# A change to a kernel

A Trainium2 kernel in Tile. Each change is traced through the code before it is run; then its result is given, and at the end why.

## The inputs

From the reference program:

~~~python
D_MODEL = 1024
BATCH = 1
SEQ = 256
DEPTH = 2
HEAD_DIM = 64
BLOCK = 128
RMS_EPS = 1e-6
SWA_Q_HEADS = 8
SWA_KV_HEADS = 2
SWA_WINDOW = 128
FOX_HEADS = 8
SSM_EXPAND = 2
SSM_D_INNER = SSM_EXPAND * D_MODEL
SSM_HEAD_DIM = 64
SSM_HEADS = SSM_D_INNER // SSM_HEAD_DIM
SSM_GROUPS = 4
SSM_STATE = 128
SSM_CONV = 4
SSM_CHUNK = 128
D_FF = 2816
N_ATTN_LAYERS = (DEPTH + 1) // 2
N_SSM_LAYERS = DEPTH // 2
SWA_Q_W = SWA_Q_HEADS * HEAD_DIM
SWA_KV_W = SWA_KV_HEADS * HEAD_DIM
FOX_W = FOX_HEADS * HEAD_DIM
ATTN_SPLITS = np.cumsum([SWA_Q_W, SWA_KV_W, SWA_KV_W, FOX_W, FOX_W, FOX_W]).tolist()
ATTN_IN_W = SWA_Q_W + 2 * SWA_KV_W + 3 * FOX_W + FOX_HEADS
ATTN_OUT_W = SWA_Q_W + FOX_W
SSM_BC_W = SSM_GROUPS * SSM_STATE
SSM_CONV_W = SSM_D_INNER + 2 * SSM_BC_W
SSM_IN_W = SSM_D_INNER + SSM_CONV_W + SSM_HEADS
kernel_name = "hybrid_swa_fox_mamba2_macaron"
_first_inputs = setup_inputs
_narrow_inputs = setup_inputs
~~~

The reference program's inputs, by name, type and shape:

~~~text
x: float32 [1, 256, 1024]
ffn1_norm: float32 [2, 1024]
ffn1_w_gate: float32 [2, 1024, 2816]
ffn1_w_up: float32 [2, 1024, 2816]
ffn1_w_down: float32 [2, 2816, 1024]
mix_norm: float32 [2, 1024]
ffn2_norm: float32 [2, 1024]
ffn2_w_gate: float32 [2, 1024, 2816]
ffn2_w_up: float32 [2, 1024, 2816]
ffn2_w_down: float32 [2, 2816, 1024]
attn_w_in: float32 [1, 1024, 2312]
attn_forget_bias: float32 [1, 8]
swa_q_norm: float32 [1, 64]
swa_k_norm: float32 [1, 64]
swa_sinks: float32 [1, 8]
fox_q_norm: float32 [1, 64]
fox_k_norm: float32 [1, 64]
attn_w_out: float32 [1, 1024, 1024]
ssm_w_in: float32 [1, 1024, 5152]
ssm_conv_w: float32 [1, 4, 3072]
ssm_conv_b: float32 [1, 3072]
ssm_dt_bias: float32 [1, 32]
ssm_a_log: float32 [1, 32]
ssm_d_skip: float32 [1, 32]
ssm_norm: float32 [1, 2048]
ssm_w_out: float32 [1, 2048, 1024]
~~~

## The kernel

This version passes the check below.

~~~python
from contextlib import ExitStack
import concourse.bass as bass
import concourse.tile as tile
from concourse import mybir
from concourse.masks import make_identity
from concourse._compat import with_exitstack
F32 = mybir.dt.float32
F32R = mybir.dt.float32r
AF = mybir.ActivationFunctionType
ALU = mybir.AluOpType
AX = mybir.AxisListType
P = 128
S = 256
D = 1024
KT = D // P
DFF = 2816
NFT = DFF // P
HD = 64
EPS = 1e-6
BIG = 1.0e30
NB = 8
RAW = 4
PF = 3
TAIL = 4
L_N0, L_N1 = 6.5, 4.0
HIGH = 300
WARM = 6
CONV = 100
L_HEAD, L_FG, L_SM, L_PT = 7.0, 20.0, 5.0, 2.5
L_DT, L_GATE, L_S0, L_S1, L_S2, L_S3, L_SD = 12.0, 9.0, 3.0, 5.0, 1.0, 2.0, 6.0
WIN = 3
QNX = 0
QFX = 0
QAX = 0
QSX = 0
QGX = 0
TLS = False
L_F1, L_F2 = 0.0, 0.0
NCL = 16
SEGB = 1
C_FL = 0
C_DT = C_FL + KT * 32
C_CW = C_DT + KT * 32
C_CB = C_CW + 24 * 4
C_QA = C_CB + 24
C_KA = C_QA + 1
C_QF = C_KA + 1
C_KF = C_QF + 1
C_FB = C_KF + 1
C_DB = C_FB + 1
C_AL = C_DB + 1
NSM = C_AL + 1
class Weights:
    def __init__(self, nc, raw, hl, src):
        self.nc, self.raw, self.hl, self.src = nc, raw, hl, src
        self.n = src.shape[0]
        self.loaded = self.split = self.next = self.freed = 0
        self.raws, self.parts = {}, {}
    def load(self, upto):
        while self.loaded < min(upto, self.n):
            t = self.raw.tile([P, 1024], F32, tag="raw", name="raw")
            if self.loaded:
                self.nc.sync.dma_start(t, self.src[self.loaded])
            self.raws[self.loaded] = t
            self.loaded += 1
    def ahead(self, upto):
        upto = min(upto, self.freed + NB, self.n)
        while self.split < upto:
            u = self.split
            self.load(u + RAW)
            w = self.raws.pop(u)
            hi = self.hl.tile([P, 1024], F32R, tag="hi", name="hi")
            lo = self.hl.tile([P, 1024], F32R, tag="lo", name="lo")
            n = 1024 if u > 1 else 512 if u else 256
            for c in range(0, 1024, n):
                cs = slice(c, c + n)
                self.nc.scalar.copy(hi[:, cs], w[:, cs])
                self.nc.vector.tensor_tensor(lo[:, cs], w[:, cs], hi[:, cs].bitcast(F32), ALU.subtract)
            self.parts[u] = (hi, lo)
            self.split += 1
    def take(self):
        u = self.next
        self.next += 1
        self.ahead(u + 1 + PF)
        assert u < self.split
        return self.parts.pop(u)
    def free(self, n=1):
        self.freed += n
@with_exitstack
def tile_trunk(ctx, tc, x, wp, sm, gains, ssm_norm, sinks, dskip, out):
    nc = tc.nc
    QN, QF, QA, QS, QG = ((nc.sync, nc.scalar, nc.gpsimd)[q] for q in (QNX, QFX, QAX, QSX, QGX))
    V, A, G, T = nc.vector, nc.scalar, nc.gpsimd, nc.tensor
    cp = ctx.enter_context(tc.tile_pool(name="cp", bufs=1))
    raw = ctx.enter_context(tc.tile_pool(name="rawp", bufs=RAW))
    hl = ctx.enter_context(tc.tile_pool(name="hlp", bufs=NB))
    st = ctx.enter_context(tc.tile_pool(name="stp", bufs=4))
    ps = ctx.enter_context(tc.tile_pool(name="psp", bufs=4, space=bass.MemoryType.PSUM))
    pt = ctx.enter_context(tc.tile_pool(name="ptp", bufs=2, space=bass.MemoryType.PSUM))
    pb_ = ctx.enter_context(tc.tile_pool(name="pbp", bufs=2, space=bass.MemoryType.PSUM))
    dr = ctx.enter_context(tc.tile_pool(name="drp", bufs=1, space=bass.MemoryType.DRAM))
    def bank():
        return ps.tile([P, 512], F32, tag="mm", name="mm")
    def sbank():
        return pb_.tile([P, 512], F32, tag="sb", name="sb")
    def tbank():
        return pt.tile([P, 512], F32, tag="tp", name="tp")
    h = cp.tile([P, KT, S], F32, name="h")
    gn = cp.tile([P, 6 * KT], F32, name="gn")
    smt = cp.tile([P, NSM], F32, name="smt")
    W = Weights(nc, raw, hl, wp)
    nc.sync.dma_start(gn, gains)
    W.load(1)
    for a in ((h[:, 0:1, :], x[:, 0:1, :]), (W.raws[0][:, 0:512], wp[0, :, 0:512]),
              (h[:, 1:2, :], x[:, 1:2, :]), (h[:, 2:4, :], x[:, 2:4, :]),
              (W.raws[0][:, 512:], wp[0, :, 512:]), (h[:, 4:6, :], x[:, 4:6, :]),
              (h[:, 6:8, :], x[:, 6:8, :])):
        nc.sync.dma_start(*a)
    ident = cp.tile([P, P], F32, name="ident")
    make_identity(nc, ident)
    mhalf = cp.tile([P, 8], F32, name="mhalf")
    V.memset(mhalf, -0.5)
    one2 = cp.tile([P, 2], F32, name="one2")
    V.memset(one2, 1.0)
    A.activation(one2, one2, AF.Copy)
    xh = cp.tile([P, KT, S], F32R, name="xh")
    xl = cp.tile([P, KT, S], F32R, name="xl")
    bg, due, deps = [], {}, {}
    now = [0.0]
    def step(g):
        try:
            due[g] = now[0] + (next(g) or 0.0)
        except StopIteration:
            if g in bg:
                bg.remove(g)
    def post(*gens, delay=0.0, after=()):
        for g in gens:
            due[g] = now[0] + delay
            deps[g] = after
            bg.append(g)
    def tick(dt):
        now[0] += dt
        ready = [g for g in bg if not any(d in bg for d in deps[g])]
        for g in ready[:WIN]:
            if due[g] <= now[0]:
                step(g)
    def need(*gens):
        for g in gens:
            if g in bg:
                need(*deps[g])
            while g in bg:
                step(g)
    def split_evac(dh, dl, src):
        i = A.copy(dh, src)
        V.tensor_tensor(dl, src, dh.bitcast(F32), ALU.subtract)
        return i
    def rstd_of(ssq, n, add=None):
        r = st.tile([P, n], F32, tag="rstd", name="rstd")
        if add is None:
            G.tensor_scalar(r, ssq, EPS, None, ALU.add)
        else:
            G.tensor_scalar(r, ssq, add, EPS, ALU.add, ALU.add)
        G.tensor_tensor(r, r, mhalf[:, 0:n], ALU.pow)
        return r
    sqa = cp.tile([P, 512], F32, name="sqa")
    rn = {}
    def refresh(b, norm, sq=True):
        for k in (2 * b, 2 * b + 1):
            g = gn[:, norm * KT + k : norm * KT + k + 1]
            i = A.activation(xh[:, k, :], h[:, k, :], AF.Copy, scale=g)
            V.scalar_tensor_tensor(xl[:, k, :], h[:, k, :], g, xh[:, k, :].bitcast(F32),
                                   ALU.mult, ALU.subtract)
        if sq:
            squares(b)
        return i
    def squares(b):
        q = sqa if b == 0 else cp.tile([P, 512], F32, tag="sq", name="sqb", bufs=2)
        A.activation(q, h[:, 2 * b : 2 * b + 2, :].rearrange("p k c -> p (k c)"), AF.Square,
                     scale=1.0 / 32.0)
        if b:
            G.tensor_tensor(sqa, sqa, q, ALU.add)
        if b == 3:
            G.tensor_tensor(sqa[:, 0:S], sqa[:, 0:S], sqa[:, S : 2 * S], ALU.add)
    def norm_job():
        b = tbank()
        for t in range(2):
            for e in range(2):
                c = t * P + e * 64
                T.matmul(b[e * 64 : e * 64 + 64, 2 * t : 2 * t + 2], sqa[:, c : c + 64], one2,
                         start=True, stop=True)
        with tc.high_priority(offset=HIGH):
            r = st.tile([P, 2], F32, tag="rn", name="rn")
            V.tensor_scalar(r, b[:, 0:4:2], EPS, None, ALU.add)
            G.tensor_tensor(r, r, mhalf[:, 0:2], ALU.pow)
            scr = dr.tile([1, S], F32, tag="scr_n", name="scr_n", bufs=2)
            QN.dma_start(scr.rearrange("o (t p) -> p (o t)", t=2), r)
            rB = cp.tile([P, S], F32, tag="rB", name="rB", bufs=2)
            QN.dma_start(rB, scr.partition_broadcast(P)[:, 0, :])
        rn[0], rn[1] = r, rB
        yield
    def post_norm():
        j = norm_job()
        post(j, delay=L_N0)
        return j
    def rb2():
        return rn[1][:, None, :].broadcast_to([P, 2, S])
    def pairs(acc):
        return acc.rearrange("p (k c) -> p k c", k=2)
    def mm_a(acc, sh, sl_, wh, wl, start, stop):
        T.matmul(acc, sh, wh, start=start, stop=False)
        T.matmul(acc, sh, wl, start=False, stop=False)
        T.matmul(acc, sl_, wh, start=False, stop=stop)
    def mm_b(acc, wh, wl, mh, ml, start, stop):
        T.matmul(acc, wh, mh, start=start, stop=False)
        T.matmul(acc, wh, ml, start=False, stop=False)
        T.matmul(acc, wl, mh, start=False, stop=stop)
    def chunk(nk=2, nu=4):
        accs = [bank(), bank()]
        n = 1024 // nk
        for j in range(nu):
            wh, wl = W.take()
            for t in range(2):
                ts_ = slice(t * P, (t + 1) * P)
                for i in range(nk):
                    k = j * nk + i
                    ws = slice(i * n, (i + 1) * n)
                    mm_a(accs[t][:, 0:n], xh[:, k, ts_], xl[:, k, ts_], wh[:, ws], wl[:, ws],
                         k == 0, k == KT - 1)
                tick(1.3)
            W.free()
        return accs
    def pair_t(first=False):
        acc = bank()
        us = [None, None]
        runs = [(0, 0, 6), (1, 0, 6), (0, 6, 8), (1, 6, 8)] if first else [(0, 0, 8), (1, 0, 8)]
        for q, k0, k1 in runs:
            if us[q] is None:
                us[q] = W.take()
            wh, wl = us[q]
            for k in range(k0, k1):
                ks = slice(k * P, (k + 1) * P)
                mm_b(acc[:, q * S : (q + 1) * S], wh[:, ks], wl[:, ks], xh[:, k, :], xl[:, k, :],
                     (q, k) == (0, 0), (q, k) == (1, KT - 1))
                if k % 2:
                    tick(0.65)
            if k1 == KT:
                W.free()
        return acc
    def proj_out(order, hi_of, lo_of, scale, norm, before=None):
        accs = [bank() for _ in range(4)]
        n = len(order)
        def mm(u, i, b):
            k = order[i]
            for e in range(2):
                c = slice((2 * b + e) * P, (2 * b + e + 1) * P)
                mm_b(accs[b][:, e * S : (e + 1) * S], u[0][:, c], u[1][:, c], hi_of(k), lo_of(k),
                     i == 0 and e == 0, i == n - 1 and e == 1)
            tick(0.65)
        for i in range(n - TAIL):
            if before is not None:
                before(i)
            u = W.take()
            for b in range(4):
                mm(u, i, b)
            W.free()
        if before is not None:
            for i in range(n - TAIL, n):
                before(i)
        us = [W.take() for _ in range(TAIL)]
        for b in range(4):
            for q, i in enumerate(range(n - TAIL, n)):
                mm(us[q], i, b)
                if b == 3:
                    W.free()
            with tc.high_priority(offset=HIGH):
                for e in range(2 if norm is None and b == 3 else 1):
                    ks = slice(2 * b + e, 2 * b + e + 1) if norm is None and b == 3 else slice(2 * b, 2 * b + 2)
                    hv = h[:, ks, :].rearrange("p k c -> p (k c)")
                    w = hv.shape[1]
                    V.scalar_tensor_tensor(hv, accs[b][:, e * S : e * S + w], scale, hv,
                                           ALU.mult, ALU.add)
                    if norm is None:
                        nc.sync.dma_start(out[:, ks, :], h[:, ks, :])
                if norm is not None:
                    refresh(b, norm)
        return None if norm is None else post_norm()
    def ffn(nj, norm):
        with tc.tile_pool(name="ffp", bufs=1, reuse_waits="tile") as fp:
            hth = fp.tile([P, NFT, S], F32R, name="hth")
            htl = fp.tile([P, NFT, S], F32R, name="htl")
            for f in range(0, NFT, 2):
                g_ = pair_t(f == 0)
                u_ = pair_t()
                if f == 0:
                    need(nj)
                s_ = fp.tile([P, 512], F32, tag="sil", name="sil", bufs=2)
                V.tensor_tensor(pairs(s_), pairs(g_), rb2(), ALU.mult)
                A.activation(s_, s_, AF.Silu)
                hf_ = fp.tile([P, 512], F32, tag="hf", name="hf", bufs=2)
                V.tensor_tensor(pairs(hf_), pairs(u_), rb2(), ALU.mult)
                V.tensor_tensor(hf_, hf_, s_, ALU.mult)
                split_evac(hth[:, f : f + 2, :], htl[:, f : f + 2, :], pairs(hf_))
                if f == 10 and norm == 1:
                    nc.sync.dma_start(smt, sm)
            return proj_out(list(range(NFT)), lambda k: hth[:, k, :], lambda k: htl[:, k, :],
                            0.5, norm)
    def split_small(pool, c0, n, tag, bufs):
        a = pool.tile([P, 2, n], F32R, tag=tag, name="wsm", bufs=bufs)
        A.copy(a[:, 0, :], smt[:, c0 : c0 + n])
        V.tensor_tensor(a[:, 1, :], smt[:, c0 : c0 + n], a[:, 0, :].bitcast(F32), ALU.subtract)
        return a[:, 0, :], a[:, 1, :]
    def small_proj(w2):
        acc = bank()
        o = acc[0:32, 0:S]
        wh, wl = w2
        for k in range(KT):
            ksl = slice(k * 32, (k + 1) * 32)
            T.matmul(o, wh[:, ksl], xh[:, k, :], start=(k == 0), stop=False)
            T.matmul(o, wh[:, ksl], xl[:, k, :], start=False, stop=False)
            T.matmul(o, wl[:, ksl], xh[:, k, :], start=False, stop=(k == KT - 1))
        return o
    def log1p_exp(q, xb):
        l, e, u = q
        A.activation(e, xb, AF.Abs)
        i = A.activation(e, e, AF.Exp, scale=-1.0)
        V.tensor_scalar(u, e, 1.0, None, ALU.add)
        A.activation(l, u, AF.Ln)
        V.scalar_tensor_tensor(e, u, 1.0, e, ALU.subtract, ALU.subtract)
        V.reciprocal(u, u)
        V.tensor_tensor(e, e, u, ALU.mult)
        V.tensor_tensor(l, l, e, ALU.subtract)
        return i
    def attention(nj, norm):
        with ExitStack() as es:
            ap = es.enter_context(tc.tile_pool(name="atp", bufs=1, reuse_waits="tile"))
            kfT = ap.tile([P, 4, S], F32, name="kfT")
            qfT = ap.tile([P, 4, S], F32, name="qfT")
            qaT = ap.tile([P, 4, S], F32, name="qaT")
            kaT = ap.tile([P, 2, S], F32, name="kaT")
            vf = ap.tile([P, 2, 512], F32, name="vf")
            va = ap.tile([P, 2, P], F32, name="va")
            oh = ap.tile([P, 8, S], F32R, name="oh")
            ol = ap.tile([P, 8, S], F32R, name="ol")
            fbc = ap.tile([P, 8, S], F32, name="fbc")
            nb0 = ap.tile([P, 8, P], F32, name="nb0")
            fq = ap.tile([P, 2, 32], F32, name="fq")
            snk = ap.tile([P, 8], F32, name="snk")
            msk = ap.tile([P, 2, P], F32, name="msk")
            wfl = split_small(ap, C_FL, KT * 32, "wfl", 1)
            nc.sync.dma_start(snk, sinks.partition_broadcast(P))
            V.memset(msk, 0.0)
            G.affine_select(out=msk[:, 0, :], in_=msk[:, 0, :], pattern=[[1, P]],
                            compare_op=ALU.is_ge, fill=BIG, base=-1, channel_multiplier=-1)
            G.affine_select(out=msk[:, 1, :], in_=msk[:, 1, :], pattern=[[-1, P]],
                            compare_op=ALU.is_ge, fill=BIG, base=0, channel_multiplier=1)
            def head_norm(acc, nh, dst, gcol, t, dup=1):
                w = nh * HD
                sq = ap.tile([P, 512], F32, tag="sq", name="sq", bufs=2)
                A.activation(sq[:, 0:w], acc[:, 0:w], AF.Square, scale=rs8[:, t : t + 1])
                ssq = st.tile([P, 8], F32, tag="hss", name="hss")
                V.tensor_reduce(ssq[:, 0:nh], sq[:, 0:w].rearrange("p (n d) -> p n d", n=nh),
                                AX.X, ALU.add)
                r = rstd_of(ssq[:, 0:nh], nh)
                G.tensor_scalar(r, r, rn[0][:, t : t + 1], None, ALU.mult)
                av = acc[:, 0:w].rearrange("p (n d) -> p n d", n=nh)
                hv = ap.tile([P, 512], F32, tag="hv", name="hv", bufs=2)
                for q in range(dup):
                    o_ = hv[:, 0 : w * dup].rearrange("p (n q d) -> p n q d", n=nh, q=dup)[:, :, q, :]
                    V.tensor_tensor(o_, av, r[:, :, None].broadcast_to([P, nh, HD]), ALU.mult)
                yield L_HEAD
                b = tbank()
                nt = w * dup // P
                for k in range(nt):
                    T.transpose(b[:, k * P : (k + 1) * P], hv[:, k * P : (k + 1) * P], ident)
                A.activation(dst[:, 0:nt, t * P : (t + 1) * P],
                             b[:, 0 : nt * P].rearrange("p (k c) -> p k c", k=nt),
                             AF.Copy, scale=smt[:, gcol : gcol + 1])
                yield
            def forget(acc):
                q = ap.tile([32, 4, S], F32, name="fq4")
                xb, l, lf, one = (q[:, i, :] for i in range(4))
                V.tensor_tensor(xb, acc, rn[1][0:32, :], ALU.mult)
                V.tensor_scalar(xb, xb, smt[0:32, C_FB : C_FB + 1], None, ALU.add)
                log1p_exp((l, lf, one), xb)
                V.scalar_tensor_tensor(lf, xb, 0.0, l, ALU.min, ALU.subtract)
                G.memset(one, 1.0)
                cum = xb
                V.tensor_tensor_scan(cum, one, lf, 0.0, ALU.mult, ALU.add)
                scr = dr.tile([8, S], F32, name="scr_f")
                QF.dma_start(scr, cum[0:8, :])
                QF.dma_start(fbc, scr[None, :, :].partition_broadcast(P))
                yield L_FG
                b = tbank()
                for t in range(2):
                    T.transpose(b[:, t * 32 : (t + 1) * 32], cum[:, t * P : (t + 1) * P],
                                ident[0:32, 0:32])
                V.tensor_copy(fq, b[:, 0:64].rearrange("p (t c) -> p t c", t=2))
                yield L_F1
                V.tensor_tensor(nb0, fbc[:, :, 0:P], msk[:, 1:2, :].broadcast_to([P, 8, P]), ALU.add)
                V.tensor_tensor(fbc[:, :, P:S], fbc[:, :, P:S],
                                msk[:, 1:2, :].broadcast_to([P, 8, P]), ALU.add)
                yield
            def attend(fox, t, pairs):
                K = P * (t + 1)
                npr = len(pairs)
                qT = qfT if fox else qaT
                sc = [sbank(), sbank()]
                for q, j in enumerate(pairs):
                    for e in range(2):
                        rs = slice(e * HD, e * HD + HD)
                        kT_ = kfT[rs, j, 0:K] if fox else kaT[rs, j // 2, 0:K]
                        T.matmul(sc[e][:, q * K : (q + 1) * K], qT[rs, j, t * P : (t + 1) * P],
                                 kT_, start=True, stop=True)
                nh = 2 * npr
                pb = ap.tile([P, 2, 512], F32, tag="pb", name="pb", bufs=2)
                mx = st.tile([P, 2, 4], F32, tag="mx", name="mx")
                den = st.tile([P, 2, 4], F32, tag="den", name="den")
                for e in range(2):
                    sv = sc[e][:, 0 : npr * K].rearrange("p (n k) -> p n k", n=npr)
                    pv = pb[:, e, 0 : npr * K].rearrange("p (n k) -> p n k", n=npr)
                    if fox:
                        h0 = 2 * pairs[0] + e
                        nb = (fbc if t else nb0)[:, h0 : h0 + 2 * npr - 1 : 2, :]
                    else:
                        nb = msk.rearrange("p a b -> p (a b)")[:, None, S - K : S].broadcast_to([P, npr, K])
                    V.scalar_tensor_tensor(pv, sv, 0.125, nb, ALU.mult, ALU.subtract)
                for e in range(2):
                    pv = pb[:, e, 0 : npr * K].rearrange("p (n k) -> p n k", n=npr)
                    V.tensor_reduce(mx[:, e, 0:npr], pv, AX.X, ALU.max)
                if not fox:
                    h0 = 2 * pairs[0]
                    sk = snk[:, h0 : h0 + nh].rearrange("p (n e) -> p e n", e=2)
                    V.tensor_tensor(mx[:, :, 0:npr], mx[:, :, 0:npr], sk, ALU.max)
                nm = st.tile([P, 2, 4], F32, tag="nm", name="nm")
                if fox:
                    h0 = 2 * pairs[0]
                    fv = fq[:, t, h0 : h0 + nh].rearrange("p (n e) -> p e n", e=2)
                    V.tensor_tensor(mx[:, :, 0:npr], mx[:, :, 0:npr], fv, ALU.add)
                    V.tensor_tensor(nm[:, :, 0:npr], fv, mx[:, :, 0:npr], ALU.subtract)
                else:
                    V.tensor_scalar(nm[:, :, 0:npr], mx[:, :, 0:npr], -1.0, None, ALU.mult)
                for e in range(2):
                    for q in range(npr):
                        pq = pb[:, e, q * K : (q + 1) * K]
                        A.activation(pq, pq, AF.Exp, bias=nm[:, e, q : q + 1],
                                     accum_out=den[:, e, q : q + 1])
                if not fox:
                    es_ = st.tile([P, 2, 4], F32, tag="es", name="es")
                    V.tensor_tensor(es_[:, :, 0:npr], sk, mx[:, :, 0:npr], ALU.subtract)
                    A.activation(es_[:, :, 0:npr], es_[:, :, 0:npr], AF.Exp)
                    V.tensor_tensor(den[:, :, 0:npr], den[:, :, 0:npr], es_[:, :, 0:npr], ALU.add)
                rd = st.tile([P, 2, 4], F32, tag="rd", name="rd")
                V.reciprocal(rd[:, :, 0:npr], den[:, :, 0:npr])
                pv = pb[:, :, 0 : npr * K].rearrange("p e (n k) -> p e n k", n=npr)
                V.tensor_tensor(pv, pv, rd[:, :, 0:npr, None].broadcast_to([P, 2, npr, K]), ALU.mult)
                yield L_SM
                pT = ap.tile([P, 2, 512], F32, tag="pT", name="pT", bufs=2)
                for e in range(2):
                    b = tbank()
                    for k in range(npr * K // P):
                        T.transpose(b[:, k * P : (k + 1) * P], pb[:, e, k * P : (k + 1) * P], ident)
                    if e:
                        A.copy(pT[:, e, 0 : npr * K], b[:, 0 : npr * K])
                    else:
                        V.tensor_copy(pT[:, e, 0 : npr * K], b[:, 0 : npr * K])
                yield L_PT
                o = sbank()
                nk = K // P
                for q, j in enumerate(pairs):
                    for k in range(nk):
                        for e in range(2):
                            if fox:
                                c = (2 * j + e) * HD
                                v_ = vf[:, k, c : c + HD]
                            else:
                                v_ = va[:, k, (j // 2) * HD : (j // 2 + 1) * HD]
                            T.matmul(o[e * HD : (e + 1) * HD, q * P : (q + 1) * P], v_,
                                     pT[:, e, (q * nk + k) * P : (q * nk + k + 1) * P],
                                     start=(k == 0), stop=(k == nk - 1))
                kt0 = (4 if fox else 0) + pairs[0]
                split_evac(oh[:, kt0 : kt0 + npr, t * P : (t + 1) * P],
                           ol[:, kt0 : kt0 + npr, t * P : (t + 1) * P],
                           o[:, 0 : npr * P].rearrange("p (k c) -> p k c", k=npr))
                yield
            aqa = chunk()
            need(nj)
            rs8 = st.tile([P, 2], F32, tag="rs8", name="rs8")
            G.tensor_scalar(rs8, rn[0], 0.125, None, ALU.mult)
            qa_j = [head_norm(aqa[t], 8, qaT, C_QA, t) for t in range(2)]
            post(*qa_j)
            fg_j = forget(small_proj(wfl))
            post(fg_j)
            tick(2.6)
            aka = chunk(4, 2)
            for t in range(2):
                A.activation(va[:, t, :], aka[t][:, P : 2 * P], AF.Copy, scale=rn[0][:, t : t + 1])
            ka_j = [head_norm(aka[t], 2, kaT, C_KA, t, dup=2) for t in range(2)]
            post(*ka_j)
            swa = [attend(False, 0, [0, 1, 2, 3]), attend(False, 1, [0, 1]),
                   attend(False, 1, [2, 3])]
            akf = chunk()
            kf_j = [head_norm(akf[t], 8, kfT, C_KF, t) for t in range(2)]
            post(*kf_j)
            for j in kf_j:
                step(j)
            post(*swa, after=qa_j + ka_j)
            aqf = chunk()
            qf_j = [head_norm(aqf[t], 8, qfT, C_QF, t) for t in range(2)]
            post(*qf_j)
            for j in qf_j:
                step(j)
            avf = chunk()
            for t in range(2):
                A.activation(vf[:, t, :], avf[t], AF.Copy, scale=rn[0][:, t : t + 1])
            fd = qf_j + kf_j + [fg_j]
            fox = [attend(True, 0, [0, 1, 2, 3]), attend(True, 1, [0, 1]),
                   attend(True, 1, [2, 3])]
            need(*swa)
            post(*fox, after=fd)
            def before(i):
                if i >= 4:
                    need(*fox)
            return proj_out(list(range(8)), lambda k: oh[:, k, :], lambda k: ol[:, k, :],
                            1.0, norm, before)
    def ssm(nj, norm):
        with ExitStack() as es:
            sp = es.enter_context(tc.tile_pool(name="ssp", bufs=1, reuse_waits="tile"))
            CT = sp.tile([P, 4, S], F32, name="CT")
            BT = sp.tile([P, 4, S], F32, name="BT")
            yhl = {}
            db = sp.tile([P, 32], F32, name="db")
            dtn = sp.tile([P, 2, 32], F32, name="dtn")
            acn = sp.tile([P, 2, 32], F32, name="acn")
            dte = sp.tile([P, 32], F32, name="dte")
            eac = sp.tile([P, 32], F32, name="eac")
            mT = sp.tile([P, P], F32, name="mT")
            scr = dr.tile([32, S], F32, name="scr_a")
            wdt = split_small(sp, C_DT, KT * 32, "yb", 8)
            nc.sync.dma_start(db, dskip.partition_broadcast(P))
            V.memset(mT, 1.0)
            G.affine_select(out=mT, in_=mT, pattern=[[1, P]], compare_op=ALU.is_ge, fill=0.0,
                            base=0, channel_multiplier=-1)
            def dts(acc):
                q = sp.tile([32, 4, S], F32, tag="yb", name="dq4", bufs=8)
                xb, l, ad, one = (q[:, i, :] for i in range(4))
                V.tensor_tensor(xb, acc, rn[1][0:32, :], ALU.mult)
                V.tensor_scalar(xb, xb, smt[0:32, C_DB : C_DB + 1], None, ALU.add)
                first = log1p_exp((l, ad, one), xb)
                V.scalar_tensor_tensor(xb, xb, 0.0, l, ALU.max, ALU.add)
                dT, ac = xb, l
                ea = sp.tile([32, 1], F32, name="ea")
                with tc.issue_after(first.ins):
                    A.activation(ea, smt[0:32, C_AL : C_AL + 1], AF.Exp)
                V.tensor_scalar(ad, dT, ea, -1.0, ALU.mult, ALU.mult)
                G.memset(one, 1.0)
                for c in range(2):
                    cs = slice(c * P, (c + 1) * P)
                    V.tensor_tensor_scan(ac[:, cs], one[:, cs], ad[:, cs], 0.0, ALU.mult, ALU.add)
                QA.dma_start(scr, ac)
                de = sp.tile([32, P], F32, name="de")
                A.activation(de, ac[:, 0:P], AF.Exp, scale=-1.0, bias=ac[:, P - 1 : P])
                yield L_DT
                b = tbank()
                i32 = ident[0:32, 0:32]
                for t in range(2):
                    T.transpose(b[:, t * 32 : (t + 1) * 32], dT[:, t * P : (t + 1) * P], i32)
                    T.transpose(b[:, 64 + t * 32 : 96 + t * 32], ac[:, t * P : (t + 1) * P], i32)
                T.transpose(b[:, 128:160], de, i32)
                V.tensor_copy(dtn, b[:, 0:64].rearrange("p (t c) -> p t c", t=2))
                V.tensor_copy(acn, b[:, 64:128].rearrange("p (t c) -> p t c", t=2))
                V.tensor_copy(dte, b[:, 128:160])
                A.activation(eac, acn[:, 1, :], AF.Exp)
                yield
            def conv2(acc, cts, dsts):
                xr = sp.tile([P, 512], F32, tag="cvx", name="cvx", bufs=2)
                V.tensor_tensor(pairs(xr), pairs(acc), rb2(), ALU.mult)
                for q in range(2):
                    ct, dst = cts[q], dsts[q]
                    a_ = xr[:, q * S : (q + 1) * S]
                    o_ = sp.tile([P, S], F32, tag="cv", name="cv", bufs=2)
                    cw = smt[:, C_CW + ct * 4 : C_CW + ct * 4 + 4]
                    A.activation(o_, a_, AF.Identity, scale=cw[:, 3:4],
                                 bias=smt[:, C_CB + ct : C_CB + ct + 1])
                    for d_ in range(1, 4):
                        V.scalar_tensor_tensor(o_[:, d_:S], a_[:, 0 : S - d_], cw[:, 3 - d_ : 4 - d_],
                                               o_[:, d_:S], ALU.mult, ALU.add)
                    A.activation(dst, o_, AF.Silu)
            y1, ngs = {}, {}
            def ssd(g, xT):
                hs = slice(g * 8, g * 8 + 8)
                sg = sp.tile([P, 2, 8, P], F32, tag="seg", name="seg", bufs=SEGB)
                for c in range(2):
                    QS.dma_start(sg[:, c], scr[None, hs, c * P : (c + 1) * P].partition_broadcast(P))
                b = tbank()
                for c in range(2):
                    cs = slice(c * P, (c + 1) * P)
                    T.matmul(b[:, cs], BT[:, g, cs], CT[:, g, cs], start=True, stop=True)
                T.transpose(b[:, 256:384], BT[:, g, 0:P], ident)
                cb = sp.tile([P, 2, P], F32, tag="cb", name="cb", bufs=2)
                V.tensor_tensor(cb, b[:, 0:S].rearrange("p (c l) -> p c l", c=2),
                                mT[:, None, :].broadcast_to([P, 2, P]), ALU.mult)
                bn = sp.tile([P, P], F32, tag="bn", name="bn", bufs=2)
                A.copy(bn, b[:, 256:384])
                yield L_S0
                xd, yD = [], []
                yt = sp.tile([P, 2, 8, HD], F32, tag="yb", name="y1", bufs=8)
                xd = []
                for c in range(2):
                    b = tbank()
                    for k in range(4):
                        T.transpose(b[:, k * P : (k + 1) * P], xT[:, k, c * P : (c + 1) * P], ident)
                    bv = b.rearrange("p (n d) -> p n d", n=8)
                    A.copy(yt[:, c], bv)
                    xd_ = sp.tile([P, 8, HD], F32, tag="xd", name="xd", bufs=2)
                    V.tensor_tensor(xd_, bv, dtn[:, c, hs, None].broadcast_to([P, 8, HD]), ALU.mult)
                    G.tensor_tensor(yt[:, c], yt[:, c], db[:, hs, None].broadcast_to([P, 8, HD]), ALU.mult)
                    xd.append(xd_)
                    yield
                xe = sp.tile([P, 8, HD], F32, tag="xe", name="xe", bufs=2)
                V.tensor_tensor(xe, xd[0], dte[:, hs, None].broadcast_to([P, 8, HD]), ALU.mult)
                for c in range(2):
                    for q in range(8):
                        m = sg[:, c, q, :]
                        (V if c * 8 + q < NCL else G).tensor_scalar(
                            m, m, acn[:, c, g * 8 + q : g * 8 + q + 1], 0.0, ALU.subtract, ALU.min)
                A.activation(sg, sg, AF.Exp)
                for c in range(2):
                    V.tensor_tensor(sg[:, c], sg[:, c], cb[:, c : c + 1, :].broadcast_to([P, 8, P]), ALU.mult)
                    yield L_S1 + L_S2 * c
                bs = sbank()
                T.matmul(bs, bn, xe.rearrange("p n d -> p (n d)"), start=True, stop=True)
                sta = sp.tile([P, 512], F32, tag="sta", name="sta", bufs=1)
                A.copy(sta, bs)
                yield L_S3
                for c in range(2):
                    b = sbank()
                    for q in range(8):
                        for e in range(2):
                            es_ = slice(e * 64, e * 64 + 64)
                            T.matmul(b[es_, q * HD : (q + 1) * HD], sg[:, c, q, es_], xd[c][:, q, :],
                                     start=True, stop=True)
                    V.tensor_tensor(yt[:, c], yt[:, c], b.rearrange("p (n d) -> p n d", n=8), ALU.add)
                    yield
                b = sbank()
                T.matmul(b, CT[:, g, P:S], sta, start=True, stop=True)
                tmp = sp.tile([P, 8, HD], F32, tag="xe", name="tmp", bufs=2)
                V.tensor_tensor(tmp, b.rearrange("p (n d) -> p n d", n=8),
                                eac[:, hs, None].broadcast_to([P, 8, HD]), ALU.mult)
                V.tensor_tensor(yt[:, 1], yt[:, 1], tmp, ALU.add)
                y1[g] = yt
                yield
            def gate(g, t, sz):
                if t == 0:
                    yhl[g] = (sp.tile([P, 4, S], F32R, tag="yb", name="yh", bufs=8),
                              sp.tile([P, 4, S], F32R, tag="yb", name="yl", bufs=8))
                    ngs[g] = sp.tile([P, 512], F32, tag="ng", name="ng", bufs=1)
                    QG.dma_start(ngs[g], ssm_norm[:, g * 512 : (g + 1) * 512].partition_broadcast(P))
                yh, yl = yhl[g]
                y = y1[g][:, t].rearrange("p n d -> p (n d)")
                V.tensor_tensor(y, y, sz, ALU.mult)
                ssq = st.tile([P, 1], F32, tag="gss", name="gss")
                A.activation(sz, y, AF.Square, scale=512.0 ** -0.5, accum_out=ssq)
                r = rstd_of(ssq, 1)
                V.scalar_tensor_tensor(sz, y, r, ngs[g], ALU.mult, ALU.mult)
                yield L_GATE
                b = tbank()
                for k in range(4):
                    T.transpose(b[:, k * P : (k + 1) * P], sz[:, k * P : (k + 1) * P], ident)
                ts_ = slice(t * P, (t + 1) * P)
                split_evac(yh[:, :, ts_], yl[:, :, ts_],
                           b.rearrange("p (k c) -> p k c", k=4))
                yield
            def silu_z(accs):
                r = []
                for t in range(2):
                    s_ = sp.tile([P, 512], F32, tag="sz", name="sz", bufs=4)
                    A.activation(s_, accs[t], AF.Silu, scale=rn[0][:, t : t + 1])
                    r.append(s_)
                return r
            jobs, gates = [], []
            def pair(cts, dsts, first=False):
                acc = pair_t(first)
                if first:
                    need(nj)
                with tc.high_priority(offset=CONV):
                    conv2(acc, cts, dsts)
            for g in range(4):
                pair((16 + g, 20 + g), (BT[:, g, :], CT[:, g, :]), g == 0)
                if g == 0:
                    jd = dts(small_proj(wdt))
                    post(jd)
                    tick(2.6)
                if g > 1:
                    need(jobs[g - 2])
                xT = sp.tile([P, 4, S], F32, tag="xsT", name="xsT", bufs=2)
                for q in range(0, 4, 2):
                    pair((g * 4 + q, g * 4 + q + 1), (xT[:, q, :], xT[:, q + 1, :]))
                jobs.append(ssd(g, xT))
                post(jobs[g], delay=L_SD, after=[jd] + jobs[:g])
                az = chunk()
                if g > 1:
                    need(*gates[g - 2])
                sz = silu_z(az)
                gates.append([gate(g, t, sz[t]) for t in range(2)])
                post(*gates[g], after=[jobs[g]])
            def before(i):
                if i % 4 == 0:
                    need(*gates[i // 4])
            return proj_out(list(range(16)), lambda k: yhl[k // 4][0][:, k % 4, :],
                            lambda k: yhl[k // 4][1][:, k % 4, :], 1.0, norm, before)
    warm = tbank()
    for _ in range(WARM):
        T.matmul(warm[:, 0:P], ident, ident, start=True, stop=True)
    refresh(0, 0, False)
    W.ahead(1)
    refresh(1, 0, False)
    refresh(2, 0, False)
    W.ahead(2)
    last = refresh(3, 0, False)
    W.ahead(3)
    with tc.issue_after(last.ins):
        for b in range(4):
            squares(b)
    nj = post_norm()
    nj = ffn(nj, 1)
    nj = attention(nj, 2)
    nj = ffn(nj, 3)
    nj = ffn(nj, 4)
    nj = ssm(nj, 5)
    ffn(nj, None)
    assert W.next == W.n, (W.next, W.n)
def _pack(i):
    import numpy as np
    units = []
    def cols(w, c0, n):
        a = w[:, c0 : c0 + n].reshape(KT, P, n).transpose(1, 0, 2).reshape(P, KT * n)
        for j in range(KT * n // 1024):
            units.append(a[:, j * 1024 : (j + 1) * 1024])
    def rows(w, order):
        for k in order:
            units.append(w[k * P : (k + 1) * P, :])
    def ffn(nm, l):
        g, u, d = i[nm + "_w_gate"][l], i[nm + "_w_up"][l], i[nm + "_w_down"][l]
        for f in range(0, NFT, 2):
            for w in (g, u):
                for q in range(2):
                    cols(w, (f + q) * P, P)
        rows(d, range(NFT))
    ffn("ffn1", 0)
    w = i["attn_w_in"][0]
    cols(w, 0, 512)
    cols(w, 512, 256)
    cols(w, 1280, 512)
    cols(w, 768, 512)
    cols(w, 1792, 512)
    rows(i["attn_w_out"][0], range(8))
    ffn("ffn2", 0)
    ffn("ffn1", 1)
    w = i["ssm_w_in"][0]
    for g in range(4):
        for c in (4096 + g * P, 4608 + g * P):
            cols(w, c, P)
        for c in range(4):
            cols(w, 2048 + g * 512 + c * P, P)
        cols(w, g * 512, 512)
    rows(i["ssm_w_out"][0], range(16))
    ffn("ffn2", 1)
    wp = np.ascontiguousarray(np.stack(units))
    sm = np.zeros((P, NSM), np.float32)
    def padded(w, n, c):
        a = np.zeros((KT, P, 32), np.float32)
        a[:, :, 0:n] = w.reshape(KT, P, n)
        sm[:, c : c + KT * 32] = a.transpose(1, 0, 2).reshape(P, KT * 32)
    padded(i["attn_w_in"][0][:, 2304:2312], 8, C_FL)
    padded(i["ssm_w_in"][0][:, 5120:5152], 32, C_DT)
    sm[:, C_CW : C_CW + 96] = i["ssm_conv_w"][0].T.reshape(24, P, 4).transpose(1, 0, 2).reshape(P, 96)
    sm[:, C_CB : C_CB + 24] = i["ssm_conv_b"][0].reshape(24, P).T
    for nm, c in (("swa_q_norm", C_QA), ("swa_k_norm", C_KA), ("fox_q_norm", C_QF), ("fox_k_norm", C_KF)):
        sm[:, c] = np.concatenate([i[nm][0], i[nm][0]])
    sm[0:8, C_FB] = i["attn_forget_bias"][0]
    sm[0:32, C_DB] = i["ssm_dt_bias"][0]
    sm[0:32, C_AL] = i["ssm_a_log"][0]
    gains = np.stack([i["ffn1_norm"][0], i["mix_norm"][0], i["ffn2_norm"][0],
                      i["ffn1_norm"][1], i["mix_norm"][1], i["ffn2_norm"][1]])
    return {
        "x": np.ascontiguousarray(i["x"][0].T.reshape(KT, P, S).transpose(1, 0, 2)),
        "wp": wp,
        "sm": sm,
        "gains": np.ascontiguousarray(gains.reshape(6, KT, P).transpose(2, 0, 1).reshape(P, 6 * KT)),
        "ssm_norm": np.ascontiguousarray(i["ssm_norm"]),
        "sinks": np.ascontiguousarray(i["swa_sinks"]),
        "dskip": np.ascontiguousarray(i["ssm_d_skip"]),
    }
def kernel(**inputs):
    import numpy as _np
    import concourse.bacc as _bacc
    import concourse.tile as _tile
    from concourse import mybir as _mybir
    from concourse.bass_utils import run_bass_kernel_spmd as _run
    packed = _pack({k: _np.asarray(v) for k, v in inputs.items()})
    nc = _bacc.Bacc("TRN2", target_bir_lowering=False, num_devices=1)
    arrays, args = {}, []
    for name, a in packed.items():
        arrays[f"in_{name}_dram"] = a
        args.append(nc.dram_tensor(f"in_{name}_dram", a.shape, _mybir.dt.from_np(a.dtype), kind="ExternalInput").ap())
    args.append(nc.dram_tensor("out_0_dram", (P, KT, S), _mybir.dt.float32, kind="ExternalOutput").ap())
    with _tile.TileContext(nc, schedule_with_timeline_sim=TLS) as tc:
        tile_trunk(tc, *args)
    r = _run(nc, [arrays], core_ids=[0])
    o = r.results[0]["out_0_dram"]
    return _np.ascontiguousarray(o.transpose(2, 1, 0)).reshape(1, S, D)
~~~

## The check

Each version is built for the chip and then run in the instruction-level simulator with its race detector on. The run must end, and the outputs must be finite and agree with the reference within bounds. A version can fail by a data race, a semaphore race, a deadlock, NaN or inf, wrong values, a read of memory that it has not written, or a refusal by the build. The simulator fills memory that was never written with NaN and refuses most reads of bytes that still belong to an earlier tile. Tile gives a tile its slot at its first write; tiles of one tag take their slots in the order in which the code first writes them, while other ready work may be reordered; a deadlock over slots is found when the kernel is built.

## Change 1, to the kernel above

~~~diff
--- before.py
+++ after.py
@@ -36,7 +36,8 @@
 QGX = 0
 TLS = False
 L_F1, L_F2 = 0.0, 0.0
-NCL = 16
+NAC = 1
+XEP = 0
 SEGB = 1
 C_FL = 0
 C_DT = C_FL + KT * 32
@@ -531,15 +532,12 @@
             db = sp.tile([P, 32], F32, name="db")
             dtn = sp.tile([P, 2, 32], F32, name="dtn")
             acn = sp.tile([P, 2, 32], F32, name="acn")
+            nac = sp.tile([P, 2, 32], F32, name="nac")
             dte = sp.tile([P, 32], F32, name="dte")
             eac = sp.tile([P, 32], F32, name="eac")
-            mT = sp.tile([P, P], F32, name="mT")
             scr = dr.tile([32, S], F32, name="scr_a")
             wdt = split_small(sp, C_DT, KT * 32, "yb", 8)
             nc.sync.dma_start(db, dskip.partition_broadcast(P))
-            V.memset(mT, 1.0)
-            G.affine_select(out=mT, in_=mT, pattern=[[1, P]], compare_op=ALU.is_ge, fill=0.0,
-                            base=0, channel_multiplier=-1)
             def dts(acc):
                 q = sp.tile([32, 4, S], F32, tag="yb", name="dq4", bufs=8)
                 xb, l, ad, one = (q[:, i, :] for i in range(4))
@@ -568,6 +566,7 @@
                 T.transpose(b[:, 128:160], de, i32)
                 V.tensor_copy(dtn, b[:, 0:64].rearrange("p (t c) -> p t c", t=2))
                 V.tensor_copy(acn, b[:, 64:128].rearrange("p (t c) -> p t c", t=2))
+                V.tensor_scalar(nac, acn, -1.0, None, ALU.mult)
                 V.tensor_copy(dte, b[:, 128:160])
                 A.activation(eac, acn[:, 1, :], AF.Exp)
                 yield
@@ -591,14 +590,16 @@
                 sg = sp.tile([P, 2, 8, P], F32, tag="seg", name="seg", bufs=SEGB)
                 for c in range(2):
                     QS.dma_start(sg[:, c], scr[None, hs, c * P : (c + 1) * P].partition_broadcast(P))
+                for c in range(2):
+                    G.affine_select(out=sg[:, c], in_=sg[:, c], pattern=[[0, 8], [1, P]],
+                                    compare_op=ALU.is_ge, fill=-BIG, base=0, channel_multiplier=-1)
                 b = tbank()
                 for c in range(2):
                     cs = slice(c * P, (c + 1) * P)
                     T.matmul(b[:, cs], BT[:, g, cs], CT[:, g, cs], start=True, stop=True)
                 T.transpose(b[:, 256:384], BT[:, g, 0:P], ident)
                 cb = sp.tile([P, 2, P], F32, tag="cb", name="cb", bufs=2)
-                V.tensor_tensor(cb, b[:, 0:S].rearrange("p (c l) -> p c l", c=2),
-                                mT[:, None, :].broadcast_to([P, 2, P]), ALU.mult)
+                A.copy(cb, b[:, 0:S].rearrange("p (c l) -> p c l", c=2))
                 bn = sp.tile([P, P], F32, tag="bn", name="bn", bufs=2)
                 A.copy(bn, b[:, 256:384])
                 yield L_S0
@@ -617,13 +618,16 @@
                     xd.append(xd_)
                     yield
                 xe = sp.tile([P, 8, HD], F32, tag="xe", name="xe", bufs=2)
-                V.tensor_tensor(xe, xd[0], dte[:, hs, None].broadcast_to([P, 8, HD]), ALU.mult)
+                (G if XEP else V).tensor_tensor(xe, xd[0], dte[:, hs, None].broadcast_to([P, 8, HD]), ALU.mult)
                 for c in range(2):
-                    for q in range(8):
-                        m = sg[:, c, q, :]
-                        (V if c * 8 + q < NCL else G).tensor_scalar(
-                            m, m, acn[:, c, g * 8 + q : g * 8 + q + 1], 0.0, ALU.subtract, ALU.min)
-                A.activation(sg, sg, AF.Exp)
+                    m = sg[:, c]
+                    if c < NAC:
+                        for q in range(8):
+                            A.activation(m[:, q, :], m[:, q, :], AF.Exp,
+                                         bias=nac[:, c, g * 8 + q : g * 8 + q + 1])
+                    else:
+                        V.tensor_tensor(m, m, acn[:, c, hs, None].broadcast_to([P, 8, P]), ALU.subtract)
+                        A.activation(m, m, AF.Exp)
                 for c in range(2):
                     V.tensor_tensor(sg[:, c], sg[:, c], cb[:, c : c + 1, :].broadcast_to([P, 8, P]), ALU.mult)
                     yield L_S1 + L_S2 * c
~~~

### Trace

1. The diff in order.
 - Constants: `NCL` goes; `NAC = 1` and `XEP = 0` arrive.
 - `ssm` tiles: `nac` [P, 2, 32] F32 is added in pool `sp` (bufs=1, its own tag). `mT` [P, P] goes, with its `V.memset` and `G.affine_select`.
 - `dts`, second half: `V.tensor_scalar(nac, acn, -1.0, None, ALU.mult)` is added.
 - `ssd` start: two `G.affine_select` in place on `sg[:, c]` (tag "seg", one slot), pattern `[[0, 8], [1, P]]`, fill `-BIG`.
 - `cb` (tag "cb", 2 slots) is now a ScalarE copy out of the `tbank()` bank, unmasked.
 - `xe`: the engine is selected by `XEP`.
 - Decay block: 16 `tensor_scalar` subtract/min operations and one Exp over `sg` become 8 biased Exps for c = 0, and one `V.tensor_tensor` plus one Exp for c = 1.

2. Names. Does anything still read `NCL` or `mT`? `NCL` stood only in the removed conditional of `ssd`, and `mT` only in its own setup and the old `cb` multiply. The `mx`, `msk` and `mhalf` tiles are separate. `BIG` is 1.0e30 at module level, so `-BIG` is a plain float. No dangling name is left.

3. Space. `nac` holds 2*32*4 = 256 bytes per partition, while `mT` held 128*4 = 512. The pool does not grow.

4. Who writes `nac` before its first read? `dts` writes `acn` by `V.tensor_copy(acn, b[:, 64:128]...)`, then all 64 columns of `nac` on the next line. Readers are in `ssd(g)`, posted with `after=[jd] + jobs[:g]`. `tick` runs a job only when none of its deps is in `bg`, and `need` drains `deps[g]` first. Therefore every `nac` read is traced after the write. The write itself follows `acn` on VectorE, where the Trainium skill warns that the drain does not make a read-after-write safe. Tile tracks the overlap on the tile and emits the semaphore, so this pair is ordered.

5. Indices of `nac`: g = 0, q = 0 gives column 0:1; g = 1, q = 3 gives 11:12; g = 3, q = 7 gives 31:32. All lie in 32 columns, each operand is [P, 1] fp32. A per-partition bias pointer is a legal ACTIVATE operand, and the softmax code uses `bias=nm[...]` in the same shape.

6. Layout and direction of the mask. `sg[p, c, q, l]` is the DMA broadcast of `scr`, so it holds the cumulative sum at position l for head g*8+q, the same on each partition. Partition p is the source position. The select value is l - p + 0*q. For p = 0 every l is kept; for p = 64, l = 63 gives -1 and is filled while l = 64 gives 0 and is kept; for p = 127 only l = 127 is kept. The removed mask used `pattern=[[1, P]]`, base 0, multiplier -1, fill 0.0, which has the same kept set. The pattern counts 8 and 128 match the free shape [8, 128] of `sg[:, c]`.

7. Does the select meet unwritten bytes? The two DMAs write `sg[:, 0]` and `sg[:, 1]`, 8*128 elements each, and each select reads exactly one of those halves. `scr` [32, S] is written whole by `QA.dma_start(scr, ac)` in the first half of `dts`, already traced. GpSimd operates in SBUF here, so the ban on its touching PSUM is not met. Tile's tracking makes the select wait for the DMA's full completion.

8. Can the single "seg" slot lock up now that a Pool instruction sits behind the DMA? For g = 1, the DMA needs `sg` of g = 0 released. Its last readers are the `T.matmul(b[es_, ...], sg[:, c, q, es_], ...)` lines of `ssd(0)`. Since `jobs[1]` depends on `jobs[0]`, these are traced before the g = 1 DMA. They need `sg` and `xd` work whose Pool part, the select on `sg`, is also traced earlier in `ssd(0)`. No instruction of job 0 depends on the select of job 1. The same holds at g = 3 with job 2. The chain has no cycle.

9. Numbers for c = 0. The kept entries give exp(ac[l] - ac[p]). `ad` is dT*exp(a_log)*-1 with dT nonnegative, hence the scan within each chunk falls or stays level and for l >= p the difference is at most 0. At l = p it is the DMA value minus the transposed value of the same number, so at worst a rounding crumb and exp stays about 1. The removed `min` mattered for l < p, where the difference could be large positive; those entries are now -1e30. ACTIVATE forms -1e30 + nac = about -1e30, a finite value, and exp of it saturates at 0. No infinity appears before or after.

10. Numbers for c = 1. `acn[:, 1, hs, None].broadcast_to([P, 8, P])` goes [P, 8] to [P, 8, 1] to [P, 8, P], matching m. Subtraction from -1e30 remains finite, then Exp gives 0. The sign agrees with the c = 0 branch, which adds -acn. The in-place operand coincides exactly with the output, not shifted, so the two-port overlap hazard described in the Trainium skill's page on VectorE: DVE Perf Modes is not formed; `tensor_tensor` has no 2-port mode anyway.

11. Does an unmasked `cb` leak? The upper entries of B·C are finite dot products, and the later `V.tensor_tensor(sg[:, c], sg[:, c], cb...)` multiplies them by 0. The result is 0, as when the mask sat in `cb`. Kept entries have the same product as before.

12. The ScalarE copy reads `b[:, 0:256]` after both matmuls, and `bn` reads 256:384 after the transpose. Could the copy collide with TensorE's transpose into the same bank? The PSUM page makes bank x quadrant the danger, and Tile serializes same-bank pairs of two engines. The output shape [P, 2, P] equals the view, fp32 to SBUF, so that is closed.

13. `XEP = 0` keeps `xe` on VectorE with identical operands. The neighbours of the changed Exps are all tracked accesses on `sg`; the matmuls still follow the `cb` multiplies.

14. Weighing: no fault was found. The riskiest new access is the in-place select on the DMA-filled, single-slot `sg`; its order is closed by `after=[jd] + jobs[:g]` together with tile tracking, and its values by `fill=-BIG` ahead of `AF.Exp`. A residual doubt is the zero-step select pattern, on which the Trainium skill does not say anything. The forecast is that the version passes.

Verdict before the run: it passes the check (chance of passing: 90 in 100).

### Result

The version passed the check.

## Why change 1 passed

A near version produced NaN or inf:

~~~text
NonfiniteError: dt.float32@seg_8124_set:[[2048, 128], [1, 128]]_acted has 6905 nonfinite elements, 42.144775390625%
~~~

From that version to this one:

~~~diff
--- before.py
+++ after.py
@@ -536,11 +536,7 @@
             dte = sp.tile([P, 32], F32, name="dte")
             eac = sp.tile([P, 32], F32, name="eac")
-            mT = sp.tile([P, P], F32, name="mT")
             scr = dr.tile([32, S], F32, name="scr_a")
             wdt = split_small(sp, C_DT, KT * 32, "yb", 8)
             nc.sync.dma_start(db, dskip.partition_broadcast(P))
-            V.memset(mT, 1.0)
-            G.affine_select(out=mT, in_=mT, pattern=[[1, P]], compare_op=ALU.is_ge, fill=0.0,
-                            base=0, channel_multiplier=-1)
             def dts(acc):
                 q = sp.tile([32, 4, S], F32, tag="yb", name="dq4", bufs=8)
@@ -595,4 +591,7 @@
                 for c in range(2):
                     QS.dma_start(sg[:, c], scr[None, hs, c * P : (c + 1) * P].partition_broadcast(P))
+                for c in range(2):
+                    G.affine_select(out=sg[:, c], in_=sg[:, c], pattern=[[0, 8], [1, P]],
+                                    compare_op=ALU.is_ge, fill=-BIG, base=0, channel_multiplier=-1)
                 b = tbank()
                 for c in range(2):
@@ -601,6 +600,5 @@
                 T.transpose(b[:, 256:384], BT[:, g, 0:P], ident)
                 cb = sp.tile([P, 2, P], F32, tag="cb", name="cb", bufs=2)
-                V.tensor_tensor(cb, b[:, 0:S].rearrange("p (c l) -> p c l", c=2),
-                                mT[:, None, :].broadcast_to([P, 2, P]), ALU.mult)
+                A.copy(cb, b[:, 0:S].rearrange("p (c l) -> p c l", c=2))
                 bn = sp.tile([P, P], F32, tag="bn", name="bn", bufs=2)
                 A.copy(bn, b[:, 256:384])
@@ -632,7 +630,5 @@
                         A.activation(m, m, AF.Exp)
                 for c in range(2):
-                    V.scalar_tensor_tensor(sg[:, c], sg[:, c], 1.0,
-                                           cb[:, c : c + 1, :].broadcast_to([P, 8, P]),
-                                           ALU.min, ALU.mult)
+                    V.tensor_tensor(sg[:, c], sg[:, c], cb[:, c : c + 1, :].broadcast_to([P, 8, P]), ALU.mult)
                     yield L_S1 + L_S2 * c
                 bs = sbank()
~~~

The weak place is the future half of each decay block, l < p. There the difference of cumulative sums is positive and can be large, and `ALU.subtract, ALU.min` used to cap it at 0 before Exp. The new biased Exp has no cap. What holds is `G.affine_select(out=sg[:, c], ... fill=-BIG ...)`, placed before both Exp branches: those entries become -1e30, adding `nac` leaves about -1e30, and Exp gives 0. Kept entries, l >= p, have a difference of at most about 0.

The near version had no select on `sg`. It masked in `cb` and capped with `ALU.min` only after Exp. Its message names a `seg` tile written by an activation, with row step 2048 (2*8*128) and 128 elements per partition: one of the per-head Exps. 6905 of 16384 is 42.14%, below the 8128 entries (49.6%) with l < p, which fits overflow in that half only. The simulator refused the infinities when they were written, so a later min to 1 and a zero in `cb` came too late. The deciding rule, that an activation may not produce a nonfinite value, comes from the message; the overflow follows from the code. Whether the near version's final numbers would be right on a chip: not run. With the l < p entries of `sg` exactly 0, the unmasked `A.copy(cb, ...)` adds nothing.

The trace in hindsight. The forecast was right. Step 9 decided it: it names the removed `min`, the entries l < p that could be large positive, and the -1e30 fill that precedes Exp. Step 6 supports it with the kept set, and step 11 closes the unmasked `cb`. The near run confirms the overflow that step 9 describes. The pass settles, for the simulator, the doubt in step 14 about the zero-step pattern `[[0, 8], [1, P]]`. It also agrees with step 8 that the single `seg` slot causes no deadlock. No step rested on left-out lines.

To carry over. When a clamp ahead of an exponential is removed or moved, check that every entry, including those masked later, is bounded before the Exp writes. A mask or minimum applied afterward does not satisfy a checker that tests the activation's own output.
